# A change to a kernel

A Trainium2 kernel in raw Bass. Each change is traced through the code before it is run; then its result is given, and at the end why.

## The inputs

From the reference program:

~~~python
D_MODEL = 1024
BATCH = 1
SEQ = 512
DEPTH = 2
CHUNK = 64
EPS = 1e-6
HEAD_DIM = 64
H_A = D_MODEL // (2 * HEAD_DIM)
A_PREV_CHUNKS = 8
MAX_REL_DIST = 256
H_B = D_MODEL // (2 * HEAD_DIM)
H_B_KV = H_B // 4
B_WINDOW = 128
B_PREV_CHUNKS = B_WINDOW // CHUNK
ATTN_PROJ = 3 * H_A * HEAD_DIM + H_B * HEAD_DIM + 2 * H_B_KV * HEAD_DIM
D_INNER = 2 * D_MODEL
SSM_HEAD_DIM = 64
SSM_HEADS = D_INNER // SSM_HEAD_DIM
SSM_GROUPS = 4
SSM_STATE = 128
SSM_CONV = 4
SSD_CHUNK = 64
SSM_CONV_CH = D_INNER + 2 * SSM_GROUPS * SSM_STATE
SSM_PROJ = D_INNER + SSM_CONV_CH + SSM_HEADS
D_FF = ((8 * D_MODEL // 3 + 127) // 128) * 128
FFN_CONV = 3
N_A_LAYERS = DEPTH // 2
N_B_LAYERS = DEPTH - N_A_LAYERS
CONV_WIDTH = 31
DIFF_HEADS = 8
DIFF_HEAD_DIM = 64
DIFF_V_DIM = 2 * DIFF_HEAD_DIM
ROT_DIM = DIFF_HEAD_DIM // 4
ROPE_THETA = 500000.0
Q_BLOCK = 128
MEM_TOKENS = 256
MEM_HEADS = 4
MEM_HEAD_DIM = D_MODEL // MEM_HEADS
FFN_HIDDEN = -(-(8 * D_MODEL) // (3 * 256)) * 256
def setup_inputs(seed=0):
    out = dict(first_inputs(seed))
    for name, value in second_inputs(seed + 1).items():
        if name != "x":
            out[name + "_2"] = value
    return out
def setup_inputs(seed=0):
    import zlib
    import numpy as np
    out = dict(_drawn_inputs(seed))
    spreads = {}
    factors = {'q_norm_a': 7.153,
     'k_norm_a': 7.672,
     'q_norm_b': 5.0,
     'k_norm_b': 4.255,
     'ffn_conv_b': 3.245,
     'norm_mix_2': 5.823,
     'norm_mem_2': 8.0,
     'norm_ffn_2': 4.509,
     'norm_final_2': 25.63,
     'conv_b_pw1_2': 8.0,
     'conv_b_dw_2': 4.812,
     'conv_ln_g_2': 4.957,
     'conv_ln_b_2': 8.0,
     'conv_b_pw2_2': 5.491,
     'kv_norm_2': 6.828,
     'diff_lambda_q1_2': 3.634,
     'diff_lambda_k1_2': 7.067,
     'diff_lambda_k2_2': 7.846,
     'diff_subln_g_2': 170.124,
     'sinks': 64.0}
    for name, (base, spread) in spreads.items():
        noise = np.random.default_rng([zlib.crc32(name.encode()), seed]).standard_normal(out[name].shape)
        drawn = base * np.exp(spread * noise) if base else spread * noise
        out[name] = __import__('jax').numpy.asarray(drawn.astype(out[name].dtype))
    for name, factor in factors.items():
        out[name] = (out[name] * factor).astype(out[name].dtype)
    return out
~~~

## The kernel

This version passes the check below. Parts that the changes do not touch are left out, as marked.

~~~python
import math
from contextlib import ExitStack
import numpy as np
import concourse.bass as bass
from concourse import mybir
F32 = mybir.dt.float32
F32R = mybir.dt.float32r
BF16 = mybir.dt.bfloat16
I32 = mybir.dt.int32
ALU = mybir.AluOpType
ACT = mybir.ActivationFunctionType
AX_X = mybir.AxisListType.X
ds = bass.ds
P = 128
# ... lines 15 to 17 left out
NT = S // P
# ... lines 19 to 25 left out
M = 256
CONVW = 31
# ... lines 28 to 34 left out
PROBS = 4
# ... lines 36 to 98 left out
class Unit:
    def __init__(self, scores, nk, scale, sink=None, rel=None):
        self.scores, self.nk, self.scale, self.sink, self.rel = scores, nk, scale, sink, rel
# ... lines 102 to 109 left out
def build(nc, A, out, stages=ALL):
# ... lines 111 to 113 left out
    with ExitStack() as ctx:
# ... lines 115 to 134 left out
        ident = sb("ident", [P, P])
# ... lines 136 to 156 left out
        a_prob_t = sb("a_prob_t", [P, PROBS, S])
        a_pt_t = sb("a_pt_t", [P, 2, S])
        a_stat = sb("a_stat", [P, 5, 64])
        v_tmp = a_prob_t[:, 0:2, :]
        q_root_t = a_prob_t[:, 2:4, :]
# ... lines 162 to 172 left out
        rel_dram = nc.dram_tensor("rel_table", [8, 767], F32)
# ... lines 174 to 194 left out
        o_diag = a_pt_t
# ... lines 196 to 207 left out
        c_s = a_pt_t
# ... lines 209 to 230 left out
        bank = [ctx.enter_context(nc.psum_tensor(f"bank{i}", [P, 512], F32)) for i in range(8)]
        NORM_BANK = bank[7]
# ... lines 233 to 252 left out
        a_score, a_max, a_exp, a_prob, a_turn, a_pt, a_pv, a_oh, a_ol = (
            sem(n) for n in ("a_score", "a_max", "a_exp", "a_prob", "a_turn", "a_pt", "a_pv", "a_oh", "a_ol"))
# ... lines 255 to 258 left out
        def score_bank(n, peers):
            return bank[((0, 1, 2, 7) if peers == 1 else (0, 1, 2, 4))[n % 4]]
        def turned_bank(k, peers):
            return bank[3 + k % 2 if peers == 1 else 3]
        def attn_units():
            units, turns, groups = [], [], []
            for pair in range(8):
                first = len(units)
                for half in range(2):
                    lo, hi = 64 * half, 64 * half + 64
                    for t in range(NT):
                        if pair < 4:
                            h, kc, nk, k0 = 2 * pair + half, 4 + pair, P * (t + 1), 0
                            vcol = h * 64
                            bias = [(flip[:], rel[:, h % 4, 512 - P * t:640], 0, nk),
                                    (ident_b[:], masks_b[:, 0, :], nk - P, P)]
                        else:
                            h, kc = 4 * half + pair - 4, 12
                            nk, k0 = (P, 0) if t == 0 else (2 * P, P * (t - 1))
                            vcol = 512 + 64 * half
                            bias = [(ident_b[:], alibi_b[:, h, 256 - nk:256], 0, nk)]
                        qc = pair if pair < 4 else 8 + pair - 4
                        scores = [(qk[lo:hi, qc, t * P:(t + 1) * P], qk[lo:hi, kc, k0:k0 + nk], 0, nk)] + bias
                        u = Unit(scores, nk, 0.125, None if pair < 4 else sink_c[:, h:h + 1],
                                 h if pair < 4 else None)
                        u.pv = [(v_tok[:, k0 // P + kt, vcol:vcol + 64], kt, pair, lo, hi, t)
                                for kt in range(nk // P)]
                        units.append(u)
                groups.append((first, len(units), [pair]))
            return units, groups
        UNITS = {"attn": attn_units()}
        def mem_units():
            units, groups = [], []
            for h in range(KD // 2):
                first = len(units)
                for t in range(NT):
                    scores = [(m_q[:, 2 * h + k, t * P:(t + 1) * P], m_k[:, 2 * h + k, :], 0, M) for k in range(2)]
                    u = Unit(scores, M, 0.0625)
                    u.pv = [(m_v[:, kt, (2 * h + d) * P:(2 * h + d + 1) * P], kt, 2 * h + d, 0, P, t)
                            for d in range(2) for kt in range(M // P)]
                    units.append(u)
                groups.append((first, len(units), [2 * h, 2 * h + 1]))
            return units, groups
        UNITS["mem"] = mem_units()
        def diff_units():
            units, groups = [], []
            for h in range(KD):
                first = len(units)
                for t in range(NT):
                    nk = P * (t + 1)
                    for comp in range(2):
                        lo, hi = 64 * comp, 64 * comp + 64
                        u = Unit([(d_q[lo:hi, h, t * P:(t + 1) * P], d_k[lo:hi, h, 0:nk], 0, nk),
                                  (ident_b[:], masks_b[:, 1, :], nk - P, P)], nk, 0.125)
                        u.pv = [(d_v[:, kt, h * P:(h + 1) * P], kt, h, 0, P, t) for kt in range(t + 1)]
                        units.append(u)
                groups.append((first, len(units), [h]))
            return units, groups
# ... lines 317 to 343 left out
        def _(sp):
            def load_stream(st):
                w = A["w_" + st.name]
                def turn(i, chunks):
                    for j in range(chunks):
                        k = 0
                        for t, nb in enumerate(st.slabs):
                            o = j * st.per + t
                            slot = (st.slab0 + o) % SLOTS
                            sp.wait_ge(w_split, st.slab0 + o + 1 + i * 4 * st.per)
                            src = w[ds(4 * i + j, 1), :, k * P:(k + nb) * P] if not isinstance(i, int) \
                                else w[4 * i + j:4 * i + j + 1, :, k * P:(k + nb) * P]
                            sp.dma_start(w_raw[:, slot, 0:nb * P], src.rearrange("a p n -> (a p) n")) \
                                .then_inc(w_landed[slot], 16)
                            k += nb
                turns = st.chunks // 4
                with sp.Fori(0, turns) as i:
                    turn(i, 4)
                if st.chunks % 4:
                    turn(turns, st.chunks % 4)
# ... lines 364 to 366 left out
        def _(pool):
            pool.memset(ident[:], 0.0).then_inc(init_done, 1)
# ... lines 369 to 372 left out
            pool.affine_select(out=ident[:], in_=ident[:], compare_op=ALU.not_equal, fill=1.0, base=0,
# ... lines 374 to 379 left out
            def split_stream(st, first=None):
                def turn(i, chunks, between=None):
                    for j in range(chunks):
                        for t, nb in enumerate(st.slabs):
                            o = j * st.per + t
                            if between is not None and o == SLOTS:
                                between()
                            s = st.slab0 + o
                            slot = s % SLOTS
                            n = slice(0, nb * P)
                            pool.wait_ge(w_half, s + 1 + i * 4 * st.per)
                            pool.tensor_tensor(w_lo[:, slot, n], w_raw[:, slot, n], w_hi[:, slot, n].bitcast(F32),
                                               ALU.subtract).then_inc(w_split, 1)
                turns = st.chunks // 4
                if first is not None:
                    turn(0, 4, first)
                    if 4 * st.per <= SLOTS:
                        first()
                with pool.Fori(0 if first is None else 1, turns) as i:
                    turn(i, 4)
                if st.chunks % 4:
                    turn(turns, st.chunks % 4)
            def memory_lower(l):
                def do():
                    pool.wait_ge(m_half, kv_round(l))
                    pool.tensor_tensor(m_lo[:], m_in[:], m_hi[:].bitcast(F32), ALU.subtract).then_inc(m_split, 1)
                return do
            def by_head(t, g, n):
                return t[:, 0:n, 8 * g:8 * g + 8].unsqueeze(3).broadcast_to([P, n, 8, 64])
            def ssm_weights():
                pool.wait_ge(s_tokd, 2)
                for g in range(NGRP):
                    x = s_xt[:, g % 2, :, :].rearrange("p a (h d) -> p a h d", d=64)
                    xw = s_st[:, g % 2].rearrange("p a (h d) -> p a h d", d=64)
                    pool.wait_ge(s_copied, 5 * g + 4)
                    if g >= 2:
                        pool.wait_ge(s_y, 8 * (g - 1))
                    pool.tensor_tensor(xw, x[:, 0:NT - 1], by_head(s_tok[:, 2], g, NT - 1), ALU.mult).then_inc(s_xw_d, 1)
                    pool.wait_ge(s_xw_d, g + 1)
                    pool.tensor_tensor(x, x, by_head(s_tok[:, 0], g, NT), ALU.mult).then_inc(s_xd_d, 1)
            for st in ST.values():
                split_stream(st, {"ssm_out": ssm_weights, "mem_kv0": memory_lower(0),
                                  "mem_kv1": memory_lower(1)}.get(st.name))
        @block.tensor
        def _(pe):
            nrm = [0]
            xs = [0]
            fs = [0]
            def gemm(st, hi, lo, n, ready, after=None, peel=0, tail=0, start=0, stop=None, after_i=None):
                def chunk(c, j, i):
                    b = bank[(st.chunk0 + j) % BANKS][:, 0:n]
                    pe.wait_ge(bank_free, st.chunk0 + c + 1)
                    k = 0
                    for t, nb in enumerate(st.slabs):
                        slot = (st.slab0 + j * st.per + t) % SLOTS
                        pe.wait_ge(w_split, SLOTS + st.slab0 + c * st.per + t + 1)
                        for q in range(nb):
                            if j == 0:
                                ready(k)
                            wh = w_hi[:, slot, q * P:(q + 1) * P]
                            wl = w_lo[:, slot, q * P:(q + 1) * P]
                            last = k == st.kc - 1
                            pe.matmul(b, wh, hi[:, k, 0:n], start=(k == 0), stop=False)
                            pe.matmul(b, wh, lo[:, k, 0:n], start=False, stop=False)
                            mm = pe.matmul(b, wl, hi[:, k, 0:n], start=False, stop=last)
                            k += 1
                        mm.then_inc(w_used, 1)
                    if after is not None:
                        after(c, j)
                    if after_i is not None:
                        after_i(c, j, i)
                each(pe, stop or st.chunks, chunk, peel, tail, start)
            def v_turn(src, v, new, n, bnk):
                pe.wait_ge(bank_free, new)
                pe.wait_ge(v_ready, v + 1)
                for t in range(n // P):
                    mm = pe.transpose(bnk[:, t * P:(t + 1) * P], src[:, t * P:(t + 1) * P], ident[:])
                mm.then_inc(v_turned, 1)
            def attention(units, groups, peers=1, out=None):
                U = len(units)
                u0, t0, g0 = au[0], at[0], ag[0]
                group_of = {first: g for g, (first, _, _) in enumerate(groups)}
# ... lines 462 to 472 stand in the diff
                            l, r, c0, w = u.scores[k]
                            last = k == len(u.scores) - 1
                            mm = pe.matmul(score_bank(n, peers)[:, c0:c0 + w], l, r, start=(k == 0), stop=last,
                                           skip_group_check=True)
# ... lines 477 to 516 stand in the diff
            def attn():
                st = ST["attn_in"]
                def fin(c):
                    if isinstance(c, int) and c >= 13:
                        v_turn(v_tmp[:, c % 2, :], c - 13, BANKS + st.chunk0 + c + 1, S, bank[5 + c % 2])
                        return
                    pe.wait_ge(q_sq, c + 1)
                    if not isinstance(c, int) or c >= 2:
                        pe.wait_ge(q_root, c - 1)
                    pe.matmul(bank[5 + jj[0] % 2][:], head_ones[:], sq[:, jj[0] % 2, :], start=True, stop=True)\
                        .then_inc(q_sum, 1)
                jj = [0]
                def after(c, j):
                    first_sum(c, j)
                    if isinstance(c, int) and c == 0:
                        pe.wait_ge(cst_ready, 4)
                    if j >= 1:
                        jj[0] = j - 1
                        fin(c - 1)
                    if j == 3 or (isinstance(c, int) and c == 17):
                        jj[0] = j
                        fin(c)
                gemm(st, xh, xl, S, x_ready(KD * nrm[0]), after, peel=4, tail=6)
                pe.wait_ge(q_ready, 13)
                pe.wait_ge(flip_done, 2)
                pe.wait_ge(v_ready, 2 + 5)
                vt[0] = 5
                attention(*UNITS["attn"])
                gemm(ST["attn_out"], oh, ol, S, lambda k: pe.wait_ge(a_ol, k + 1))
            vt, au, at, ag, ap = [0], [0], [0], [0], [0]
            rc = [0]
            def mem_kv(l, after=None):
                kv = ST[f"mem_kv{l}"]
                v0 = vt[0]
                def fin(c, j):
                    v_turn(v_tmp[:, j % 2, 0:M], v0 + c - KD, BANKS + kv.chunk0 + c + 1, M, bank[5 + j % 2])
                pe.wait_ge(m_split, kv_round(l))
                gemm(kv, m_hi, m_lo, M, lambda k: None, after, peel=KD, stop=KD)
                gemm(kv, m_hi, m_lo, M, lambda k: None, lagged(fin, 15), start=KD)
                vt[0] += KD
            def mem(l):
                gemm(ST[f"mem_q{l}"], xh, xl, S, x_ready(KD * nrm[0]), first_sum, peel=4)
                pe.wait_ge(bank_free, BANKS + ST[f"mem_q{l}"].chunk0 + KD)
                pe.wait_ge(v_ready, 2 + vt[0])
                g0 = ag[0]
                attention(*UNITS["mem"])
                gemm(ST[f"mem_out{l}"], oh, ol, S, lambda k: pe.wait_ge(a_ol, g0 + k + 1))
            def diff():
                kv, q = ST["diff_kv"], ST["diff_q"]
                def turn_rope(st, src, r0):
                    def fin(c, j):
                        pe.wait_ge(bank_free, BANKS + st.chunk0 + c + 1)
                        pe.wait_ge(r_done, r0 + c + 1)
                        if r0:
                            pe.wait_ge(v_ready, 2 + vt[0])
                        pe.matmul(bank[5 + j % 2][:], rot[:], src[:, c, :] if isinstance(c, int) else
                                  src[:, ds(c, 1), :].rearrange("p a n -> p (a n)"), start=True, stop=True)\
                            .then_inc(r_rot, 1)
                    return fin
                v0 = vt[0]
                def fin_v(c, j):
                    v_turn(v_tmp[:, j % 2, :], v0 + c - KD, BANKS + kv.chunk0 + c + 1, S, bank[5 + j % 2])
                def after(c, j):
                    first_sum(c, j)
                    if isinstance(c, int) and c == 0:
                        pe.wait_ge(tab_done, 1)
                    lagged(turn_rope(kv, d_k, 0), 7)(c, j)
                gemm(kv, xh, xl, S, x_ready(KD * nrm[0]), after, peel=4, stop=KD)
                gemm(kv, xh, xl, S, lambda k: None, lagged(fin_v, 15), start=KD)
                vt[0] += KD
                gemm(q, xh, xl, S, lambda k: pe.wait_ge(y_lo, k + 1), lagged(turn_rope(q, d_q, KD), 7))
                pe.wait_ge(r_done, 2 + 2 * KD)
                pe.wait_ge(v_ready, 2 + vt[0])
                g0 = ag[0]
                def out(g):
                    pe.wait_ge(o_sq, g + 1)
                    for t in range(NT):
                        mm = pe.matmul(NORM_BANK[:, NT * g + t:NT * g + t + 1], sq[:, g % 2, t * P:(t + 1) * P],
                                       ones[:, 0:1], start=True, stop=True, skip_group_check=True)
                    mm.then_inc(o_sum, 1)
# ... lines 597 to 602 left out
                attention(*UNITS["diff"], peers=2, out=out)
                mem_kv(1, spread)
                gemm(ST["diff_out"], oh, ol, S, lambda k: pe.wait_ge(a_ol, g0 + k + 1))
            def conf():
                st = ST["pw1"]
                def conv(p, q):
# ... lines 609 to 611 left out
                    for n in range(CPE):
                        mm = pe.matmul(bank[5 + q][:], c_diag[:, q, n, :], c_u[:, q, n:n + S],
                                       start=(n == 0), stop=(n == CPE - 1))
                    mm.then_inc(c_pe, 1)
# ... lines 616 to 635 left out
            def ssm():
                st = ST["ssm_in"]
                acs_of = lambda c: slice(c * P, (c + 1) * P)
                def after(c, j):
                    first_sum(c, j)
                    if isinstance(c, int) and c == 3:
                        pe.wait_ge(s_v, 1)
                        for n, src in enumerate((s_dt[:, 0, :], s_acs, s_dt[:, 1, :])):
                            for t in range(NT):
                                pe.transpose(bank[4][:, (NT * n + t) * SSMH:(NT * n + t + 1) * SSMH], src[:, acs_of(t)],
                                             ident[0:32, 0:32])
# ... lines 647 to 650 left out
                def prepare(g, r):
                    if r < 4:
# ... lines 653 to 658 left out
                        for t in range(NT):
                            mm = pe.transpose(b[:, acs_of(t)], s_xbc[:, 8 + 4 * g + r, acs_of(t)], ident[:])
                        mm.then_inc(s_turn, 1)
# ... lines 662 to 664 left out
                    for t in range(NT):
                        mm = pe.matmul(bank[4][:, acs_of(t)], s_xbc[:, g, acs_of(t)], s_xbc[:, 4 + g, acs_of(t)],
                                       start=True, stop=True, skip_group_check=True)
                    mm.then_inc(s_cbp, 1)
                    pe.wait_ge(s_copied, 5 * g + 3)
                    for t in range(NT):
                        mm = pe.transpose(bank[5][:, acs_of(t)], s_xbc[:, g, acs_of(t)], ident[:])
                    mm.then_inc(s_turn, 1)
                def inflow(g):
# ... lines 674 to 676 left out
                    for t in range(NT - 1):
                        mm = pe.matmul(bank[4 + t][:], s_xbc[:, g, acs_of(t)], s_st[:, g % 2, t, :], start=True, stop=True)
                    mm.then_inc(s_u, 1)
# ... lines 680 to 686 left out
                for n in range(SSMH + 7):
# ... lines 688 to 700 left out
                    if 0 <= k < SSMH:
                        g, f = k // 8, k // 2
                        lo = 64 * (k % 2)
                        y = bank[2 + f % 2][lo:lo + 64, :]
# ... lines 705 to 712 left out
                        for t in range(NT):
                            mm = pe.matmul(y[:, acs_of(t)], s_xt[:, g % 2, t, h], s_dk[:, k % 3, acs_of(t)],
                                           start=True, stop=(t == 0), skip_group_check=True)
                            if t:
                                mm = pe.matmul(y[:, acs_of(t)], s_st[:, g % 2, t - 1, h], s_ea[:, k % 3, acs_of(t)],
                                               start=False, stop=True, skip_group_check=True)
                        mm.then_inc(s_y, 1)
# ... lines 720 to 765 left out
        def _(dve):
            nrm = [0]
            steps = [0]
# ... lines 769 to 787 left out
            def residual(st, gain, bias=None):
                zero_acc()
                k0 = KD * nrm[0]
                def chunk(c, j, i):
                    b = bank[(st.chunk0 + j) % BANKS]
                    dve.wait_ge(w_used, SLOTS + st.slab0 + (c + 1) * st.per)
                    if bias is None:
# ... lines 795 to 801 left out
            def step(ins):
                ins.then_inc(dve_step, 1)
                steps[0] += 1
                dve.wait_ge(dve_step, steps[0])
            def attention(units, groups, peers=1, out=None, lam=None):
                U = len(units)
                u0, t0, g0 = au[0], at[0], ag[0]
                ends = {last: (g, chunks) for g, (_, last, chunks) in enumerate(groups)}
                nch = len(groups[0][2])
                for s_ in range(U + 6):
                    for lag, do in out or ():
                        if s_ - lag in ends:
                            do(ends[s_ - lag][0])
                    if s_ < U:
                        u, cs = units[s_], slice(s_, s_ + 1)
                        dve.wait_ge(a_score, u0 + s_ + 1)
                        step(dve.reduce_max(a_stat[:, 0, cs], score_bank(s_, peers)[:, 0:u.nk], AX_X))
                        if u.sink is None:
# ... lines 820 to 826 left out
                    r = s_ - 1
                    if 0 <= r < U:
                        u, cs = units[r], slice(r, r + 1)
                        dve.wait_ge(a_exp, u0 + r + 1)
                        if u.sink is not None:
                            step(dve.tensor_tensor(a_stat[:, 2, cs], a_stat[:, 2, cs], a_stat[:, 3, cs], ALU.add))
                        step(dve.reciprocal(a_stat[:, 4, cs], a_stat[:, 2, cs]))
                        pr = a_prob_t[:, r % PROBS, 0:u.nk]
                        if peers == 1:
                            dve.tensor_scalar(pr, pr, a_stat[:, 4, cs], None, ALU.mult).then_inc(a_prob, 1)
                        elif r % 2 == 0:
                            step(dve.tensor_scalar(pr, pr, a_stat[:, 4, cs], None, ALU.mult))
                        else:
                            step(dve.tensor_scalar(a_stat[:, 4, cs], a_stat[:, 4, cs], lam, None, ALU.mult))
                            first = a_prob_t[:, (r - 1) % PROBS, 0:u.nk]
                            dve.scalar_tensor_tensor(first, pr, a_stat[:, 4, cs], first, ALU.mult, ALU.add)\
                                .then_inc(a_prob, 1)
                    if s_ - 4 in ends and out is None:
                        g, chunks = ends[s_ - 4]
                        for n, ch in enumerate(chunks):
                            dve.wait_ge(a_oh, g0 + g * nch + n + 1)
                            dve.tensor_tensor(ol[:, ch, :], bank[5 + ch % 2][:], oh[:, ch, :].bitcast(F32),
                                              ALU.subtract).then_inc(a_ol, 1)
                au[0] += U
                at[0] += U // peers
                ag[0] += len(groups) * nch
# ... lines 853 to 895 left out
            c_rope = a_prob_t[:, 2, :]
            def diff(s):
# ... lines 898 to 939 left out
                def raw(g):
                    dve.wait_ge(a_pv, a_pv0 + NT * (g + 1))
                    dve.tensor_copy(d_q[:, g, :], bank[5 + g % 2][:]).then_inc(o_raw, 1)
                def diagonal(g):
# ... lines 944 to 946 left out
                    dve.tensor_tensor(o_diag[:, g % 2, :].rearrange("p (a n) -> p a n", n=P),
                                      ident[:].unsqueeze(1).broadcast_to([P, NT, P]), r, ALU.mult).then_inc(o_dia, 1)
# ... lines 949 to 957 left out
                attention(*UNITS["diff"], peers=2, lam=lam_e[:, 3:4], out=((5, raw),))
# ... lines 959 to 974 left out
            def ssm(s):
# ... lines 976 to 978 left out
                def softplus_and_sums():
# ... lines 980 to 1002 left out
                    dve.tensor_tensor(t(2)[:, 0:P].rearrange("p (a n) -> p a n", a=NT),
                                      ident[0:32, 0:32].unsqueeze(1).broadcast_to([32, NT, 32]),
# ... lines 1005 to 1105 left out
            def conf(s):
# ... lines 1107 to 1123 left out
                with dve.Fori(0, KD // 2) as i:
# ... lines 1125 to 1130 left out
                    for n in range(nst):
                        for q in range(2):
                            p, tap = 2 * i + q, CPE + n
                            w, src, y = col("dw_w", CONVW * p + tap), c_u[:, q, tap:tap + S], row(c_y, p)
                            if n == 0:
                                dve.tensor_scalar(y, src, w, col("dw_b", p), ALU.mult, ALU.add).then_inc(c_step, 1)
                            else:
                                dve.wait_ge(c_step, k0 + 2 * n + q - 1)
                                dve.scalar_tensor_tensor(y, src, w, y, ALU.mult, ALU.add).then_inc(c_step, 1)
# ... lines 1140 to 1217 left out
            def ffn(si, so, s, conv):
                norm_recip()
                st = ST[si]
                if conv:
                    dve.memset(f_g[:, 0:2], 0.0).then_inc(dve_step, 1)
                    steps[0] += 1
                    dve.wait_ge(dve_step, steps[0])
# ... lines 1225 to 1267 left out
            dve.tensor_copy(ident_b[:], ident[:]).then_inc(cst_ready, 1)
# ... lines 1269 to 1277 left out
                dve.tensor_copy(alibi_b[:], cst[:, 4 * P:].rearrange("p (a n) -> p a n", a=8)).then_inc(cst_ready, 1)
                dve.wait_ge(cst_ready, 4)
            nconv = 0
            for s in stages:
                if s == "attn":
                    attn(s)
                elif s.startswith("mem"):
                    mem(int(s[3]), s)
                elif s == "diff":
                    diff(s)
                elif s == "conf":
                    conf(s)
                elif s == "ssm":
                    ssm(s)
                elif s.startswith("ffn"):
                    ffn("ffn_in" + s[3], "ffn_out" + s[3], s, ("ffn_w" + s[3], "ffn_b" + s[3], None, nconv))
                    nconv += 1
                elif s.startswith("glu"):
                    ffn("glu_in" + s[3], "glu_out" + s[3], s, None)
                elif s == "final":
                    norm_recip()
                    for c in range(KD):
                        dve.scalar_tensor_tensor(xt[:, c, :], xt[:, c, :], col("norm_final", c), rstd[:],
                                                 ALU.mult, ALU.mult).then_inc(out_ready, 1)
        @block.scalar
        def _(act):
            nrm = [0]
            ffns = [0]
            nconv = [0]
            def xt_(c):
                return xt[:, ds(c, 1), :].rearrange("p a n -> p (a n)")
            def xh_(c):
                return xh[:, ds(c, 1), :].rearrange("p a n -> p (a n)")
            def prepare_x(ready, k0, gain):
                def chunk(c, j, i):
                    ready(c)
                    act.wait_ge(x_acc, k0 + c - 1) if (not isinstance(c, int) or k0 + c > 1) else None
                    act.activation(sq[:, j % 2, :], xt_(c), ACT.Square).then_inc(x_sq, 1)
                    act.activation(xh_(c), xt_(c), ACT.Copy, scale=col(gain, c)).then_inc(x_hi, 1)
                return chunk
            def half(s, slot, rounds):
                act.wait_ge(w_landed[slot], 16 * rounds)
                act.wait_ge(w_used, s + 1)
                act.activation(w_hi[:, slot, :], w_raw[:, slot, :], ACT.Copy).then_inc(w_half, 1)
            def next_half(st, j, i):
                for t in range(st.per):
                    o = st.slab0 + j * st.per + t + SLOTS
                    if isinstance(i, int) and o + 4 * st.per * i >= SLABS:
                        continue
                    half(o + 4 * st.per * i, o % SLOTS, o // SLOTS + 1 + i * st.per)
            def residual(st, gain):
                k0 = KD * nrm[0]
                def chunk(c, j, i):
                    act.wait_ge(bank_free, BANKS + st.chunk0 + c + 1)
                    next_half(st, j, i)
                    body(c, j, i)
                body = prepare_x(lambda c: None, k0, gain)
                each(act, KD, chunk, peel=KD if st.slab0 + st.chunks * st.per == SLABS else 0)
            def norm_root(k=None):
                nrm[0] += 1
                act.wait_ge(nrm_sum, nrm[0])
                act.activation(root, NORM_BANK[:], ACT.Sqrt, scale=1.0 / D, bias=eps[:, 0:1]).then_inc(nrm_root, 1)
            def attention(units, groups, peers=1, out=None, oh_lag=4):
                U = len(units)
                u0, t0, g0 = au[0], at[0], ag[0]
                ends = {last: (g, chunks) for g, (_, last, chunks) in enumerate(groups)}
                nch = len(groups[0][2])
                for s_ in range(U + 6):
                    for lag, do in out or ():
                        if s_ - lag in ends:
                            do(ends[s_ - lag][0])
                    if s_ < U:
                        u, cs = units[s_], slice(s_, s_ + 1)
                        act.wait_ge(a_max, u0 + s_ + 1)
                        if s_ >= PROBS:
                            act.wait_ge(a_turn, t0 + (s_ - PROBS) // peers + 1)
                        if u.sink is not None:
                            act.activation(a_stat[:, 3, cs], u.sink, ACT.Exp, bias=a_stat[:, 1, cs]).then_inc(a_aux, 1)
                        act.activation(a_prob_t[:, s_ % PROBS, 0:u.nk], score_bank(s_, peers)[:, 0:u.nk], ACT.Exp,
                                       bias=a_stat[:, 1, cs], scale=u.scale, accum_out=a_stat[:, 2, cs])\
# ... lines 1358 to 1364 stand in the diff
                            act.wait_ge(a_pv, t0 + k - 1)
                        act.activation(a_pt_t[:, k % 2, 0:u.nk], turned_bank(k, peers)[:, 0:u.nk], ACT.Copy)\
                            .then_inc(a_pt, 1)
                    if s_ - 4 in ends and out is None:
                        g, chunks = ends[s_ - 4]
                        last = groups[g][1]
                        act.wait_ge(a_pv, t0 + last // peers)
                        for ch in chunks:
                            act.activation(oh[:, ch, :], bank[5 + ch % 2][:], ACT.Copy).then_inc(a_oh, 1)
                au[0] += U
                at[0] += U // peers
                ag[0] += len(groups) * nch
            au, at, ag = [0], [0], [0]
            a_aux = sem("a_aux")
            vt = [0]
            def row(t, c):
                return t[:, c, :] if isinstance(c, int) else t[:, ds(c, 1), :].rearrange("p a n -> p (a n)")
            def value(dst, v, vc, j, n):
                act.wait_ge(v_turned, v + 1)
                act.activation(dst[:, :, ds(vc * P, P)], bank[5 + j % 2][:, 0:n].rearrange("p (a n) -> p a n", n=P),
                               ACT.Copy).then_inc(v_ready, 1)
            def mem_kv(l, before):
                kv = ST[f"mem_kv{l}"]
                v0 = vt[0]
                vt[0] += KD
                act.wait_ge(w_used, SLOTS + before)
                act.dma_start(m_in[:], A["memt"]).then_inc(m_landed, 16)
                act.wait_ge(m_landed, 16 * kv_round(l))
                act.activation(m_hi[:], m_in[:], ACT.Copy).then_inc(m_half, 1)
                def chunk(c):
                    next_half(kv, c % 4, c // 4)
                    if c > KD:
                        value(m_v, v0 + c - KD - 1, c - KD - 1, (c - 1) % 4, M)
                    if c == 2 * KD - 1:
                        value(m_v, v0 + KD - 1, KD - 1, c % 4, M)
                return chunk
            def mem(l, s):
                q = ST[f"mem_q{l}"]
                norm_root()
                each(act, KD, lambda c, j, i: next_half(q, j, i))
                attention(*UNITS["mem"])
                residual(ST[f"mem_out{l}"], GAIN[nxt[s]])
            def diff(s):
                kv, q = ST["diff_kv"], ST["diff_q"]
                ang, turns = d_t[:, 0, :], d_t[:, 1, :]
                act.dma_start(pos_i, A["pos"].broadcast_to([P, S])).then_inc(tab_in, 16)
                act.dma_start(freq[:], A["freq"]).then_inc(tab_in, 16)
                act.dma_start(rot[:], A["rot"]).then_inc(tab_in, 16)
                act.dma_start(d_q[:, 0, 0:256], A["lam"].broadcast_to([P, 256])).then_inc(lam_in, 16)
                act.wait_ge(tab_red, 1)
                act.activation(sine[:], ang, ACT.Sin).then_inc(tab_sin, 1)
                act.activation(turns, ang, ACT.Sin, scale=0.5).then_inc(tab_sin, 1)
                act.wait_ge(lam_sum, 1)
                act.activation(lam_e[:, 2:4], lam_e[:, 0:2], ACT.Exp).then_inc(lam_exp, 1)
                v0 = vt[0]
                def key(c, j, i):
                    next_half(kv, j, i)
                    if isinstance(c, int) and c == 0:
                        norm_root()
                each(act, KD, key, peel=4)
                def chunk(c, j, i):
                    next_half(kv, j, i)
                    lagged(lambda c, j: value(d_v, v0 + c - KD, c - KD, j, S), 15)(c, j)
                each(act, 2 * KD, chunk, start=KD)
                vt[0] += KD
                act.wait_ge(w_used, SLOTS + kv.slab0 + 2 * KD)
                for c in range(KD):
                    act.activation(xh[:, c, :], xt[:, c, :], ACT.Copy, scale=col("norm_mix2_1", c)).then_inc(y_hi, 1)
                each(act, KD, lambda c, j, i: next_half(q, j, i))
                chunk = mem_kv(1, q.slab0 + KD)
                def square(g):
                    act.wait_ge(o_raw, g + 1)
                    act.activation(sq[:, g % 2, :], d_q[:, g, :], ACT.Square).then_inc(o_sq, 1)
                def upper(g):
                    act.wait_ge(o_new, g + 1)
                    act.activation(oh[:, g, :], d_q[:, g, :], ACT.Copy, scale=1.0 - LAMBDA_INIT)\
                        .then_inc(a_oh, 1)
                attention(*UNITS["diff"], peers=2, out=((5, square),))
                act.wait_ge(o_sum, KD)
                act.activation(o_r[:], NORM_BANK[:, 0:NT * KD], ACT.Sqrt, scale=1.0 / P, bias=eps[:, 1:2]).then_inc(o_root, 1)
# ... lines 1445 to 1449 left out
            def ssm(s):
# ... lines 1451 to 1455 left out
                def taps(c, j, i):
                    act.wait_ge(bank_free, BANKS + st.chunk0 + c + 1)
                    next_half(st, j, i)
                    if isinstance(c, int) and c == 0:
# ... lines 1460 to 1467 left out
                        act.activation(s_one[:], ident[0:32, 0:32], ACT.Copy).then_inc(s_split, 1)
# ... lines 1469 to 1535 left out
            def conf(s):
                st = ST["pw1"]
                norm_root()
                def diag(p, q):
                    act.wait_ge(c_pe, p + 1)
                    for n in range(CPE):
                        act.activation(c_diag[:, q, n, :], ident[:], ACT.Copy,
                                       scale=col("dw_w", CONVW * p + n)).then_inc(c_dia, 1)
                def turn(i):
                    for j in range(4):
                        next_half(st, j, i)
                    for q in range(2):
                        p = 2 * i + q
                        act.wait_ge(bank_free, BANKS + st.chunk0 + 2 * p + 2)
                        act.activation(c_g[:, q, :], c_g[:, q, :], ACT.Sigmoid, bias=col("pw1_b", 2 * p + 1))\
                            .then_inc(c_sig, 1)
                    for q in range(2):
                        diag(2 * i + q, q)
                turn(0)
                with act.Fori(1, KD // 2) as i:
                    turn(i)
# ... lines 1557 to 1581 left out
            def load_rel(h, after):
                if after is not None:
                    act.wait_ge(a_score, after)
                src = bass.AP(rel_dram, h * 767, [[1, P], [1, 640]])
                act.dma_start(rel[:, h % 4, :], src).then_inc(rel_buf[h % 4], 16)
# ... lines 1587 to 1685 left out
def fcol(v):
    return np.ascontiguousarray(np.asarray(v).reshape(-1, P).T)
# ... lines 1688 to 1714 left out
def layout(I):
# ... lines 1716 to 1723 left out
    A["xt"] = np.ascontiguousarray(np.asarray(I["x"])[0].T).reshape(KD, P, S)
    A["memt"] = np.ascontiguousarray(np.asarray(I["mem_2"])[0].T.reshape(KD, P, M).transpose(1, 0, 2))
# ... lines 1726 to 1757 left out
    pair = lambda v: np.concatenate([v, v])[:, None]
    c["g_qk"] = np.concatenate([pair(I["q_norm_a"][0])] * 4 + [pair(I["k_norm_a"][0])] * 4
                               + [pair(I["q_norm_b"][0])] * 4 + [pair(I["k_norm_b"][0])], 1)
# ... lines 1761 to 1780 left out
def kernel(**inputs):
# ... lines 1782 to 1790 left out
    return np.ascontiguousarray(result.results[0]["out"].reshape(D, S).T)[None]
~~~

## The check

Each version is built for the chip and then run in the instruction-level simulator with its race detector on. The run must end, and the outputs must be finite and agree with the reference within bounds. A version can fail by a data race, a semaphore race, a deadlock, NaN or inf, wrong values, a read of memory that it has not written, or a refusal by the build. The simulator fills memory that was never written with NaN and refuses most reads of bytes that still belong to an earlier tile.

## Change 1, to the kernel above

~~~diff
--- before.py
+++ after.py
@@ -462,11 +462,11 @@
                 nch = len(groups[0][2])
                 ends = {last: g for g, (_, last, _) in enumerate(groups)}
                 def score(m):
-                    pair = (2 * m, 2 * m + 1)
-                    if m >= 2:
-                        pe.wait_ge(a_exp, u0 + 2 * m - 2)
-                    for k in range(len(units[pair[0]].scores)):
-                        for n in pair:
+                    tiles = range(peers * m, peers * (m + 1))
+                    if tiles[-1] >= 4:
+                        pe.wait_ge(a_exp, u0 + tiles[-1] - 3)
+                    for k in range(len(units[tiles[0]].scores)):
+                        for n in tiles:
                             u = units[n]
                             if u.rel is not None and n % NT == 0 and k == 1:
                                 pe.wait_ge(rel_buf[u.rel % 4], 16 * (u.rel // 4 + 1))
@@ -477,40 +477,41 @@
                             if last:
                                 mm.then_inc(a_score, 1)
                 def turn(m):
-                    for r in ((2 * m, 2 * m + 1) if peers == 1 else (2 * m + 1,)):
-                        k = r // peers
-                        src = a_prob_t[:, (r - peers + 1) % PROBS, :]
-                        pe.wait_ge(a_prob, t0 + k + 1)
-                        if k >= 3 - peers:
-                            pe.wait_ge(a_pt, t0 + k - 2 + peers)
-                        for kt in range(units[r].nk // P):
-                            mm = pe.transpose(turned_bank(k, peers)[:, kt * P:(kt + 1) * P],
-                                              src[:, kt * P:(kt + 1) * P], ident[:])
-                        mm.then_inc(a_turn, 1)
+                    u = units[peers * (m + 1) - 1]
+                    src = a_prob_t[:, peers * m % PROBS, :]
+                    pe.wait_ge(a_prob, t0 + m + 1)
+                    if m >= 3 - peers:
+                        pe.wait_ge(a_pt, t0 + m - 2 + peers)
+                    for kt in range(u.nk // P):
+                        mm = pe.transpose(turned_bank(m, peers)[:, kt * P:(kt + 1) * P], src[:, kt * P:(kt + 1) * P],
+                                          ident[:])
+                    mm.then_inc(a_turn, 1)
                 def outputs(m):
-                    rs = (2 * m, 2 * m + 1) if peers == 1 else (2 * m + 1,)
-                    if 2 * m in group_of:
-                        held = group_of[2 * m] * nch + nch - 2
+                    u = units[peers * (m + 1) - 1]
+                    if peers * m in group_of:
+                        held = group_of[peers * m] * nch + nch - 2
                         if held > 0:
                             pe.wait_ge(a_ol, g0 + held) if out is None else pe.wait_ge(o_raw, held)
-                    pe.wait_ge(a_pt, t0 + rs[-1] // peers + 1)
-                    steps = [(r, x) for r in rs for x in units[r].pv]
-                    for r, (v, kt, ch, lo, hi, t) in steps:
-                        nk = units[r].nk // P
+                    pe.wait_ge(a_pt, t0 + m + 1)
+                    nk = u.nk // P
+                    for v, kt, ch, lo, hi, t in u.pv:
                         mm = pe.matmul(bank[5 + ch % 2][lo:hi, t * P:(t + 1) * P], v,
-                                       a_pt_t[:, r // peers % 2, kt * P:(kt + 1) * P], start=(kt == 0),
+                                       a_pt_t[:, m % 2, kt * P:(kt + 1) * P], start=(kt == 0),
                                        stop=(kt == nk - 1), skip_group_check=True)
-                        if (kt, ch) == (units[r].pv[-1][1], units[r].pv[-1][2]):
-                            mm.then_inc(a_pv, 1)
-                for m in range(U // 2 + (2 if out is None else 4)):
-                    if m < U // 2:
+                    mm.then_inc(a_pv, 1)
+                T = U // peers
+                turn_lag, out_lag = (3, 4) if peers == 1 else (1, 2)
+                for m in range(T + out_lag + (0 if out is None else 2)):
+                    if m < T:
                         score(m)
-                    if out is not None and 2 * m - 6 in ends:
-                        out(ends[2 * m - 6])
-                    if 0 <= m - 2 < U // 2:
-                        outputs(m - 2)
-                    if 0 <= m - 1 < U // 2:
-                        turn(m - 1)
+                    if out is not None and peers * m - 6 in ends:
+                        out(ends[peers * m - 6])
+                    if peers == 2 and 0 <= m - out_lag < T:
+                        outputs(m - out_lag)
+                    if 0 <= m - turn_lag < T:
+                        turn(m - turn_lag)
+                    if peers == 1 and 0 <= m - out_lag < T:
+                        outputs(m - out_lag)
                 au[0] += U
                 at[0] += U // peers
                 ag[0] += len(groups) * nch
@@ -1358,7 +1359,8 @@
                             .then_inc(a_exp, 1)
                         if u.rel is not None and s_ % NT == NT - 1 and u.rel + 4 < 8:
                             load_rel(u.rel + 4, u0 + s_ + 1)
-                    for r in (() if s_ % 2 == 0 or not 0 <= s_ - 2 < U else (s_ - 3, s_ - 2) if peers == 1 else (s_ - 2,)):
+                    r = s_ - (3 if peers == 1 else 2)
+                    if 0 <= r < U and (r + 1) % peers == 0:
                         u, k = units[r], r // peers
                         act.wait_ge(a_turn, t0 + k + 1)
                         if k >= 2:
~~~

### Trace

1. Hunks in order.
   - `score(m)`: tiles become `range(peers * m, peers * (m + 1))`. The bank-reuse wait on `a_exp` becomes `u0 + tiles[-1] - 3` from tile 4 on. It touches banks 0, 1, 2, 7 (one peer) or 0, 1, 2, 4 (two peers).
   - `turn(m)`: one transpose set per call, source slot `peers * m % PROBS`, waits on `a_prob` and `a_pt`, increments `a_turn`.
   - `outputs(m)`: one unit per call, `a_pt_t` slot `m % 2`, banks 5 and 6, one `a_pv` increment.
   - PE loop: `T = U // peers`, lags (3, 4) or (1, 2). For one peer, turn now precedes outputs.
   - ACT copy: one unit per trip, `r = s_ - 3` for one peer, `s_ - 2` with odd r for two.

2. Two peers (diff), does anything change? U = 64, T = 32.
   - Tiles are (2m, 2m+1). At m = 1 the last tile is 3, so there is no wait. At m = 2 the wait is `a_exp` ≥ u0+2, and the old 2m-2 is also 2.
   - The turn source is 2m % 4; the old `(r - peers + 1) % PROBS` with r = 2m+1 is the same. The `a_pt` wait is t0+m from m = 1; the old k-2+2 is the same.
   - The loop runs 32+2+2 = 36 trips; the old count was 32+4. `2m - 6` and the order out, outputs(m-2), turn(m-1) are kept.
   - ACT: r = s_-2 with r odd means s_ odd, as before.

   The diff stage is the same instruction sequence.

3. One peer, score bank reuse. Tile 4 goes to bank 0, which tile 0 used. The wait is `a_exp` ≥ u0+1, so exp(0) has ended. exp(0) itself waited for `a_max`, which follows the DVE `reduce_max` of the same bank. Tile 7 (bank 7) waits for 4, tile 63 (bank 7) for 60, which is exp(59). Both readers of the bank are finished each time.

4. Score accumulation. For attn unit 0, k = 0 writes nk columns with `start`, then k = 1 and k = 2 add into bank 0. Formerly another tile's matmul stood between them. Could the change from K = 64 rows to K = 128 rows on one bank collide? The Trainium skill's TensorE page says matmuls start and end in program order. Its PSUM page reports the row-tile collision for different row tiles of one tiling mode; here a half-array matmul is followed by one that spans all rows, the half included. In the old order both bias matmuls of each tile also targeted the bank of their own k = 0 matmul. No collision is shown by the lines. `start` clears bits only in the tile's own bank, which holds no other open group.

5. Rel buffers. Unit 0 (h = 0) waits `rel_buf[0]` ≥ 16 at k = 1. Unit 16 (h = 4) waits for 32. ACT issues load 4 at s_ = 3 after `a_score` ≥ u0+4, when scores 0 to 3, the last users of h = 0, are complete. PE reaches score(16) only after exp(12), and ACT issues the load at s_ = 3, so the wait is met. For h = 7 the load is issued at s_ = 15 and read from unit 28.

6. Turn, one peer. turn(0) reads slot 0 after `a_prob` ≥ t0+1, into bank 3; turn(1) goes to bank 4. turn(2) goes back to bank 3 and waits `a_pt` ≥ t0+1, the copy of unit 0. turn(63) waits for 62, the copy of unit 61, also bank 4. Slot reuse: exp(4) waits `a_turn` ≥ t0+1, so turn(0) has read slot 0. Both hazards are covered.

7. `a_pt_t` slots. ACT copy k = 2 waits `a_pv` ≥ t0+1, so outputs(0) has finished with slot 0. outputs(k) waits `a_pt` ≥ t0+k+1. Each call's single `mm.then_inc(a_pv, 1)` on the last matmul matches the old condition, which fired only on the last (kt, ch). In mem that is d = 1, kt = 1, so both channels are in.

8. Can PE and ACT block each other? Steady trip m on PE is score(m), turn(m-3), outputs(m-4). Take m = 8.
   - score(8) needs exp(4), which waits `a_turn` ≥ 1, done in trip 3.
   - turn(5) needs prob(5), made by DVE at s_ = 6 from score(6) and exp(5); exp(5) needs turn(1), trip 4. It also needs `a_pt` ≥ 4, copy(3), done by ACT at s_ = 6. ACT reaches that after exp(6), which needs turn(2), trip 5. copy(3) needs turn(3), trip 6, and `a_pv` ≥ 2, outputs(1), trip 5.
   - outputs(4) needs copy(4) at ACT s_ = 7, after exp(7), which needs turn(3). copy(4) needs turn(4), trip 7, and outputs(2), trip 6.

   Every need points to an earlier PE position.

9. Group ends in mem are the tightest place: groups of 4 units, two chunks, banks 5 and 6 reused at once. outputs(4) has held = 1*2+2-2 = 2 and waits `a_ol` ≥ g0+2.
   - DVE gives this at s_ = 8. It first needs score(8), earlier in the same PE trip, and exp(7), which needs turn(3).
   - It then needs `a_oh`, from ACT at s_ = 8: exp(8) needs turn(4), trip 7; copy(5) needs turn(5), and `a_pv` ≥ 4, outputs(3), trip 7.

   Would turn(5) stand behind the blocked outputs(4)? It would if outputs came first, but `turn(m - turn_lag)` stands before the one-peer outputs call, so turn(5) is issued first. ACT proceeds, copies `oh` after `a_pv` ≥ 4, DVE forms `ol`, and PE continues. The same happens at 12 and later groups, with held 4, and so on.

10. Group ends in attn: groups of 8, one chunk. outputs(8) has held = 0 and uses bank 6 while bank 5 is drained. outputs(16), PE trip 20, waits `a_ol` ≥ g0+1, given at DVE s_ = 12. Bank 5 is free of readers by then.

11. Tail. For attn T = 64: PE trips run to 67, turn(63) at 66 and outputs(63) at 67. ACT runs to s_ = 69, copy(63) at 66, final `oh` at s_ = 68 with `a_pv` ≥ t0+64. PE's last trips need `a_exp` 64 through prob(63), at DVE s_ = 64, and copy(63). For mem T = 16: copy(15) at s_ = 18, last group at s_ = 20, within 22 trips. The counters `au`, `at` and `ag` advance as before.

12. Handoff to the next gemm, which writes banks 0 to 3. outputs(U-1) waited for the last `a_pt`, and turn(U-1) for the last `a_prob`, so all exps, maxima and transposed-bank copies have ended on the in-order ACT and DVE queues. At entry the first scores and turns follow the unchanged waits on `q_ready`, `v_ready` and `bank_free`. No new name is undefined: `ends`, `nch` and `group_of` are all still bound.

13. Weighing. No fault survives. The riskiest new access is outputs(4) in mem overwriting banks 5 and 6, with a possible cycle through `a_ol`. It is closed by the turn call that precedes it and by `pe.wait_ge(a_ol, g0 + held)`. The small remaining doubt is the back-to-back half-array and full-array matmuls of step 4. The forecast is that the version passes.

Verdict before the run: it passes the check (chance of passing: 94 in 100).

### Result

The version passed the check.

## Why change 1 passed

A near version deadlocked:

~~~text
DeadlockException: Deadlock detected!
simulate(): machine quiescent with 18 timeline(s) still parked — deadlock:
  core 0 I-14135: parked on SemWait { wait: SyncWait { sync_type: semaphore, id: 154, ant_name: Some("a_oh"), wait_mode: sem_ge_imm, wait_value: Some(17), wait_reg: None }, receive_overhead_ns: 7 }
  core 0 I-19102: parked on SemWait { wait: SyncWait { sync_type: semaphore, id: 151, ant_name: Some("a_turn"), wait_mode: sem_ge_imm, wait_value: Some(70), wait_reg: None }, receive_overhead_ns: 4 }
[cut]
~~~

From that version to this one:

~~~diff
--- before.py
+++ after.py
@@ -507,8 +507,10 @@
                     if out is not None and peers * m - 6 in ends:
                         out(ends[peers * m - 6])
-                    if 0 <= m - out_lag < T:
+                    if peers == 2 and 0 <= m - out_lag < T:
                         outputs(m - out_lag)
                     if 0 <= m - turn_lag < T:
                         turn(m - turn_lag)
+                    if peers == 1 and 0 <= m - out_lag < T:
+                        outputs(m - out_lag)
                 au[0] += U
                 at[0] += U // peers
~~~

The easiest place to break is a group end in `mem`: four units per group, and every group uses banks 5 and 6.

- In trip 8, `outputs(4)` waits with `held` = 2 for `a_ol` ≥ g0+2.
- DVE gives those increments at `s_` = 8, after `a_oh`. ACT raises `a_oh` only after its copy of unit 5 in the same trip.
- That copy waits for `a_turn` ≥ t0+6, which comes from `turn(5)`, also in PE trip 8.

PE runs its queue in order, so `turn(5)` must be issued before `outputs(4)`. The line that does this is the second call, `if peers == 1 and 0 <= m - out_lag < T:`, placed below `turn(m - turn_lag)`.

The near version called `outputs` first. Its message fits the cycle: `attn` leaves t0 at 64, so `a_turn` at 70 is the copy of unit 5. `a_oh` at 17 is the first chunk of a group if g0 is 16. `attn` adds 8 of that, and the other 8 would come from left-out lines. The parked PE instruction is cut from the message, so `outputs(4)` waiting on `a_ol` is the likely third party.

The deciding rule comes from the code: an in-order queue must not hold a wait ahead of the instruction that the wait depends on.

The trace in hindsight. The forecast was right. Step 9 decided it: it took `mem`, found `outputs(4)` waiting for `a_ol` ≥ g0+2, followed that through `a_oh` and copy(5) to `turn(5)`, and named the call order as what breaks the cycle. The near run parks on exactly that copy, t0+6 = 70. Step 10's slack in `attn` also holds: `outputs(16)` needs only the first group's `a_ol`, due at `s_` = 12. The pass settles step 4's doubt for the simulator only; half-array matmuls followed by full-array ones on a chip were not run.

To carry over. When the lags or call order of a software pipeline over in-order queues change, trace the shortest group's end. Check that no call which waits for a bank's evacuation precedes, on the same queue, the call that the evacuating engine must pass first.
